# A change to a kernel

A Trainium2 kernel in raw Bass. Each change is traced through the code before it is run; then its result is given, and at the end why.

## The inputs

From the reference program:

~~~python
D_MODEL = 1024
BATCH = 1
SEQ = 512
DEPTH = 2
GRID_W = 64
CTX_LEN = 256
N_MOD = 9
D_FF = 2816
MACARON = 0.5
A_HEADS = 8
QK_NOPE = 64
QK_ROPE = 32
V_DIM = 64
Q_RANK = 384
KV_RANK = 256
A_WIDTH = A_HEADS * V_DIM
ATTN_SCALE = 1.0 / math.sqrt(QK_NOPE + QK_ROPE)
ROPE_BASE = 10000.0
Q_BLOCK = 128
CHUNK = 128
B_GROUPS = 4
B_GROUP_CH = 128
B_WIDTH = B_GROUPS * B_GROUP_CH
OFF_KV = Q_RANK
OFF_KR = Q_RANK + KV_RANK
OFF_B = OFF_KR + QK_ROPE
IN_E = OFF_B + 2 * B_WIDTH
CONV_W = 31
LN_EPS = 1e-5
RMS_EPS = 1e-6
ALPHA = (2 * DEPTH) ** 0.25
BETA = (8 * DEPTH) ** -0.25
N_EVEN = (DEPTH + 1) // 2
N_ODD = DEPTH // 2
_first_inputs = first_inputs
_narrow_inputs = first_inputs
DEPTH_2 = 1
GLA_HEADS = 4
GLA_DK = 128
GLA_DV = 128
GLA_RANK = 16
GLA_TAU = 16.0
GLA_CHUNK = 16
DIL_PATTERNS = ((128, 1), (512, 4), (2048, 16))
DIL_GROUPS = 3
DIL_HEADS = 4
DIL_DH = 128
DIL_BLOCK = 128
N_GROUPS = 4
EXPERTS_PER_GROUP = 8
N_EXPERTS = N_GROUPS * EXPERTS_PER_GROUP
TOP_K = 2
def setup_inputs(seed=0):
    out = dict(first_inputs(seed))
    for name, value in second_inputs(seed + 1).items():
        if name != "x":
            out[name + "_2"] = value
    return out
def setup_inputs(seed=0):
    import zlib
    import numpy as np
    out = dict(_drawn_inputs(seed))
    spreads = {}
    factors = {'gla_out_norm_g_2': 3.579,
     'dil_q_norm_g_2': 8.0,
     'dil_k_norm_g_2': 8.0,
     'b_branch_gate_2': 8.0,
     'b_router_group_2': 6.793,
     'b_router_expert_2': 6.36,
     'norm2_g_2': 2.827}
    for name, (base, spread) in spreads.items():
        noise = np.random.default_rng([zlib.crc32(name.encode()), seed]).standard_normal(out[name].shape)
        drawn = base * np.exp(spread * noise) if base else spread * noise
        out[name] = jnp.asarray(drawn.astype(out[name].dtype))
    for name, factor in factors.items():
        out[name] = (out[name] * factor).astype(out[name].dtype)
    return out
~~~

## The kernel

This version passes the check below. Parts that the changes do not touch are left out, as marked.

~~~python
import math
from contextlib import ExitStack
import concourse.bass as bass
from concourse import mybir
P = 128
ACT = mybir.ActivationFunctionType
ALU = mybir.AluOpType
AXX = mybir.AxisListType.X
F32 = mybir.dt.float32
F32R = mybir.dt.float32r
U32 = mybir.dt.uint32
I32 = mybir.dt.int32
D = 1024
KD = D // P
S = 512
# ... lines 16 to 25 left out
HEADS = 8
# ... lines 27 to 38 left out
EXPERTS = 32
# ... lines 40 to 42 left out
SLOTS = 4
# ... lines 44 to 86 left out
class WeightRing:
# ... lines 88 to 90 left out
        self.used = {}
    def plan(self, bodies, tail, source, per=SLOTS):
        self.sections.append((self.total, per, bodies, tail, source))
        self.total += per * bodies + tail
    def _load(self, sp, n, i, r):
        base, per, _, _, source = self.sections[n]
# ... lines 97 to 100 left out
        elif base + per * i + r >= SLOTS:
            before = base + per * i + r - SLOTS
# ... lines 103 to 110 left out
        for n, (base, per, bodies, tail, _) in enumerate(self.sections):
# ... lines 112 to 129 left out
    def ahead(self, sp, *used):
# ... lines 131 to 133 left out
        base, per, bodies, tail, _ = self.sections[self.entered - 1]
# ... lines 135 to 170 left out
def plan_weights(k):
# ... lines 172 to 227 left out
    def merge(view, i, r):
# ... lines 229 to 247 left out
def load_and_modulate(k, chosen, gate_rows):
    nc, a, W = k.nc, k.a, k.weights
    NT = T0 // P
    with ExitStack() as st:
# ... lines 252 to 275 left out
        def _(sp):
            for name in FIRST:
                sp.dma_start(vec[COLUMN[name]:COLUMN[name] + KD, 0, :], k.flat[name]).then_inc(s_first, 16)
            sp.dma_start(k.ident[:], a["k_ident"]).then_inc(s_con, 16)
# ... lines 280 to 283 left out
        def _(pool):
            pool.memset(k.ones[:], 1.0).then_inc(s_clear, 1)
# ... lines 286 to 301 left out
        def _(pe):
# ... lines 303 to 324 left out
            pe.transpose(half(6)[:, 512 - 2 * KD:512], vec[0:2 * KD, 0, :], k.ident[0:2 * KD, 0:2 * KD]).then_inc(s_vt, 1)
# ... lines 326 to 378 left out
        def _(dve):
# ... lines 380 to 410 left out
            dve.wait_ge(s_vc, 2)
# ... lines 412 to 417 stand in the diff
        for at, width in halves:
# ... lines 419 to 421 left out
def ffn_stage(k, name, l, s, idx, segments, extra=None, norm=None, gate=None):
    nc, W = k.nc, k.weights
    T = sum(n for _, _, n in segments)
# ... lines 425 to 428 left out
    with ExitStack() as st:
# ... lines 430 to 447 left out
        G, U, Y = k.PS[0:2], k.PS[2:4], k.PS[0:2]
        CREDIT = 2
        @block.sync
        def _(sp):
            def used(first, n):
# ... lines 453 to 466 left out
        def _(pe):
# ... lines 468 to 513 left out
            def columns(i, n, steps):
                before = sum(extras_of(n, extra)[:steps[0]])
                for q in range(before, before + sum(extras_of(n, extra)[c] for c in steps)):
                    pe.wait_ge(s_acc, i * (A * KD * conds) + (q + 1) * KD * conds)
                    for half in range(2):
                        j = i * (2 * A) + (2 * (extra.first + q) + half)
                        for w in range(conds):
                            out = cols[:, j:j + 1, w] if isinstance(j, int) else cols[:, bass.ds(j, 1), w]
                            ins = pe.matmul(out, acc[:, q % slots, w, half * P:(half + 1) * P], k.ones[:, 0:1], start=True, stop=True)
                    ins.then_inc(s_col, 1)
            if gate:
                chosen, rows = gate
# ... lines 526 to 531 stand in the diff
        @block.scalar
        def _(act):
# ... lines 534 to 537 left out
            def group(i, n, last=False):
                for c in range(n + 4):
                    if c < n:
                        for b in range(2):
                            f = 2 * (c // 2) + b
                            if c % 2 == 0:
# ... lines 544 to 546 left out
                                act.activation(tmp[:, b, :], G[b][:, 0:T], ACT.Silu).then_inc(s_silu, 1)
# ... lines 548 to 569 left out
        def _(dve):
# ... lines 571 to 576 left out
            def group(i, n, last=False):
                for c in range(n + 4):
                    for b in range(2):
# ... lines 580 to 589 left out
                        elif c % 2:
                            dve.wait_ge(s_silu, i * FG + (f + 1))
                            dve.wait_ge(s_tile, i * (2 * CH) + (2 * c + b + 1))
                            dve.tensor_tensor(tmp[:, b, :], tmp[:, b, :], U[b][:, 0:T], ALU.mult).then_inc(s_mul, 1)
                            dve.wait_ge(s_fhi, i * FG + (f + 1))
                            dve.tensor_tensor(f_lo[:, f, :], tmp[:, b, :], f_hi[:, f, :].bitcast(F32), ALU.subtract).then_inc(s_flo, 1)
                    before = sum(extras_of(n, extra)[:c])
# ... lines 597 to 661 left out
class Boundary:
    def __init__(self, k, st, name, ledger, columns, bufs, operand, keeps=True, **changed):
# ... lines 664 to 668 left out
        self.base = dict(ledger.done)
# ... lines 670 to 675 stand in the diff
    def wait(self, eng, what, n, u):
# ... lines 677 to 679 left out
    def wait_added(self, eng, n, u):
        self.wait(eng, "added", n, u)
    def wait_columns(self, eng):
        eng.wait_ge(self.ledger.cols, self.nth)
    def bank(self, u, m):
        r = 4 * u + m % 3
        return self.k.PS[r // 2][:, 512 * (r % 2):512 * (r % 2) + HALF]
# ... lines 687 to 690 left out
        return self.source[:, kk, HALF * u:HALF * u + HALF]
# ... lines 692 to 700 stand in the diff
        self.wait(act, "centred", kk + 1, u)
# ... lines 702 to 720 left out
    def dve_centre(self, dve, u, kk):
        if kk == 0:
            self.wait(dve, "mean", 1, u)
# ... lines 724 to 730 left out
    def dve_rs(self, dve, u):
        self.wait(dve, "var", 1, u)
# ... lines 733 to 791 left out
class Activated(Boundary):
# ... lines 793 to 795 left out
    def wait_added(self, eng, n, u):
        eng.wait_ge(self.finished, n)
# ... lines 798 to 806 left out
    def act_square(self, act, u, kk):
        self.wait(act, "centred", kk + 1, u)
        if u and kk == 0:
            self.wait(act, "var", 1, 0)
        self.inc(act.activation(self.sq[:, kk, :], self.x(u, kk), ACT.Square), "squared", u)
    def dve_rs(self, dve, u):
        self.wait(dve, "var", 1, u)
# ... lines 814 to 829 left out
        self.inc(dve.tensor_tensor(self.h_lo[:, kk, at], self.z[:, kk % 4, :], self.h_hi[:, kk, at].bitcast(F32), ALU.subtract), "lo", u)
class Twice(Boundary):
# ... lines 832 to 841 left out
    def act_square(self, act, u, kk):
        if u and kk == 0:
            self.wait(act, "var", 2, 0)
# ... lines 845 to 856 left out
    def dve_rs_again(self, dve, u):
        self.wait(dve, "var", 2, u)
# ... lines 859 to 881 left out
class Opening:
    def region(self, w, c):
        return w[:, SLOT * (c % 2):SLOT * (c % 2) + SLOT]
    def pe_head(self, pe, nb, during):
        k = self.k
        for u in range(2):
            for c in range(2):
                hi, lo = (wide(self.region(w, c)) for w in (self.w_hi, self.w_lo))
# ... lines 890 to 895 stand in the diff
                        bank = k.PS[2 * c + b][:, 512 * u:512 * u + HALF]
# ... lines 897 to 901 left out
class Ffn(Opening):
# ... lines 903 to 916 left out
        self.loads = 2 + FGS * self.per + len(group_loads(FREST, extra))
# ... lines 918 to 929 left out
    def sync(self, sp):
        def used(first, n):
# ... lines 932 to 938 left out
    def pe_columns(self, pe, i, n, steps):
        before = sum(extras_of(n, self.extra)[:steps[0]])
# ... lines 941 to 956 left out
    def pe_chunk(self, pe, i, n, c, x_ready=None):
        k = self.k
        G, U, Y = k.PS[0:2], k.PS[2:4], k.PS[0:2]
        pe.wait_ge(self.s_lo, i * CH + (c + 1))
        rows = KD if c < n else n
        hi, lo = (wide(self.region(w, c), 256, rows) for w in (self.w_hi, self.w_lo))
        x_hi, x_lo = (self.h_hi, self.h_lo) if c < n else (self.f_hi, self.f_lo)
        bank = (Y if c >= n else U if c % 2 else G)
# ... lines 965 to 1026 left out
    def act_gate(self, act, i, c, halves=False):
        k = self.k
        for b in range(2):
            f = 2 * (c // 2) + b
            tmp = self.tmp[:, b, :]
            if c % 2 == 0:
# ... lines 1033 to 1035 left out
                G = by_bank(k.PS[b]) if halves else k.PS[b][:, 0:S]
                act.activation(split_halves(tmp) if halves else tmp, G, ACT.Silu).then_inc(self.s_silu, 1)
# ... lines 1038 to 1040 left out
    def act_group(self, act, i, n, last=False, first=False, tail=False):
# ... lines 1042 to 1069 left out
    def dve_gate(self, dve, i, c, halves=False):
        k = self.k
        for b in range(2):
# ... lines 1073 to 1076 left out
            cut, U = (split_halves(tmp), by_bank(k.PS[2 + b])) if halves else (tmp, k.PS[2 + b][:, 0:S])
# ... lines 1078 to 1089 left out
    def dve_modulation(self, dve, i, n, c):
        before = sum(extras_of(n, self.extra)[:c])
# ... lines 1092 to 1105 left out
    def dve_group(self, dve, i, n, last=False, first=False, tail=False, between=lambda c: None):
# ... lines 1107 to 1134 left out
class Projection:
# ... lines 1136 to 1140 left out
        self.loads = 4
    PIECES = 2
# ... lines 1143 to 1150 left out
    def bank(self, nb, u, x):
        return self.k.PS[0][:, 512 * x + HALF * u:512 * x + HALF * u + HALF] if x < 2 else nb.bank(u, x)
# ... lines 1153 to 1160 left out
    def dve_first(self, dve, x):
# ... lines 1162 to 1173 left out
        hi, lo = (wide(self.region(w, 0)) for w in (self.w_hi, self.w_lo))
# ... lines 1175 to 1203 left out
class Convolution(Opening):
    def __init__(self, k, st, name, bufs, base, Y, out, tmp, diag):
# ... lines 1206 to 1210 left out
        self.s_diag, self.s_tap, self.s_acc, self.s_out = sem("diagonals"), sem("taps"), sem("sums"), sem("convolved")
        self.loads = 8
# ... lines 1213 to 1228 left out
        hi, lo = (wide(self.region(w, c)) for w in (self.w_hi, self.w_lo))
# ... lines 1230 to 1237 left out
    def bank(self, m):
        return self.k.PS[m % 4][:, 512:1024]
    def pe_taps(self, pe, m):
# ... lines 1241 to 1243 left out
        if m >= 4:
            pe.wait_ge(self.s_out, m - 3)
# ... lines 1246 to 1249 left out
    def act_diagonals(self, act, upto):
        for n in range(self.n_diag, upto):
# ... lines 1252 to 1254 left out
            act.activation(self.diag[:, n % 8, :], self.k.ident[:], ACT.Copy, scale=self.wdw((n - self.first_diag[m]) * KD + m)).then_inc(self.s_diag, 1)
# ... lines 1256 to 1300 left out
    def dve_taps(self, dve, q, during):
# ... lines 1302 to 1305 left out
        last = {}
        for step in range(TAPS - min(ON_PE[m] for m in pair)):
            for m in pair:
# ... lines 1309 to 1314 left out
                else:
                    dve.wait_ge(self.s_acc, last[m])
# ... lines 1317 to 1322 left out
    def dve_out(self, dve, tiles):
        for m in tiles:
            dve.wait_ge(self.s_tap, self.first_diag[m + 1])
            dve.tensor_tensor(self.out[:, m, 0:S], self.bank(m), self.out[:, m, 0:S], ALU.add).then_inc(self.s_out, 1)
# ... lines 1327 to 1344 left out
class Halves:
# ... lines 1346 to 1351 left out
        self.loads = 4
# ... lines 1353 to 1367 left out
    def pe_half(self, pe, before, nb, u, during):
        for j, c in enumerate(self.ORDER[u]):
            pe.wait_ge(self.s_lo[c], 1)
            hi, lo = (wide(self.region(part, c)) for part in range(2))
            def step(b, kk):
# ... lines 1373 to 1375 left out
                if kk == KD - 1:
# ... lines 1377 to 1382 stand in the diff
                    step(1, kk)
# ... lines 1384 to 1392 left out
class Gates(Opening):
    def __init__(self, k, st, name, bufs, base, out):
# ... lines 1395 to 1397 left out
        self.s_hi, self.s_lo, self.s_tile, self.s_out = sem("weights_hi"), sem("weights_lo"), sem("tiles"), sem("gates")
        self.loads = 2
# ... lines 1400 to 1408 left out
    def act_out(self, act):
        for m in range(4):
            act.wait_ge(self.s_tile, m + 1)
            act.activation(split_halves(self.out[:, m, :]), by_bank(self.k.PS[m]), ACT.Silu).then_inc(self.s_out, 1)
        act.wait_ge(self.s_out, 4)
def centre_and_square(dve, nb, u, during=lambda kk: None):
# ... lines 1415 to 1420 left out
def scale_and_split(dve, nb, u, during=lambda kk: None):
# ... lines 1422 to 1428 left out
    def __init__(self, nb, gate, order, bank, following, first=0, done=None, free=(4, 6), sums=(3, 4, 1), adds=None):
        self.nb, self.gate, self.order, self.bank, self.following, self.first = nb, gate, order, bank, following, first
# ... lines 1431 to 1456 left out
        nb, following = self.nb, self.following
# ... lines 1458 to 1473 left out
        nb, m = self.nb, self.order[u][x]
# ... lines 1475 to 1510 left out
        nb = self.nb
# ... lines 1512 to 1520 left out
        nb, following = self.nb, self.following
# ... lines 1522 to 1541 left out
        nb, following = self.nb, self.following
# ... lines 1543 to 1564 left out
        self.nb, self.following, self.after, self.order = nb, following, after, [list(range(KD))] * 2
# ... lines 1566 to 1581 left out
        nb = self.nb
# ... lines 1583 to 1595 left out
        nb, after = self.nb, self.after
# ... lines 1597 to 1612 left out
def trunk(k, room, operand, gates):
    nc, W = k.nc, k.weights
    with ExitStack() as st:
# ... lines 1616 to 1623 left out
        def base(stage):
            at.append(at[-1] + stage.loads)
            return stage
        of_col = lambda n, first=0: k.col[:, COLUMN[n] + first:COLUMN[n] + first + KD]
        n01 = Modulated(k, st, "n01", ledger, 0, 2, 8, norm_bufs, operand)
        n02 = Modulated(k, st, "n02", ledger, 1, 0, 16, norm_bufs, operand)
# ... lines 1630 to 1636 stand in the diff
            conv_out = convolved.enter_context(nc.sbuf_tensor("trunk_convolved", [P, KD, S], F32))
            spare = [convolved.enter_context(nc.sbuf_tensor(f"trunk_spare{i}", [P, SLOT], F32R)) for i in range(2)]
# ... lines 1639 to 1647 left out
        last = base(Gates(k, st, "g_gates", in_bufs, at[-1], gates))
        cn.source, cn.finished = conv_out, conv.s_out
# ... lines 1650 to 1667 left out
        def _(pool):
# ... lines 1669 to 1673 left out
            for kk in range(KD):
                n10.pool_rescale(pool, kk)
            to_back.pool(pool)
            to_three.pool(pool)
# ... lines 1678 to 1683 stand in the diff
            def through(stage, over):
# ... lines 1685 to 1700 left out
            to_back.pe_first_half(pe)
# ... lines 1702 to 1707 stand in the diff
            out.act_first(act, 0)
# ... lines 1709 to 1714 left out
            n01.wait(act, "tiles", 2, 1)
# ... lines 1716 to 1734 left out
        def _(dve):
# ... lines 1736 to 1765 left out
            n10.wait_kept(dve)
# ... lines 1767 to 1771 left out
def running_sum(dve, k, T, m, wait_tile, done):
# ... lines 1773 to 1775 left out
    before = k.X[:, 0, 0:T] if m == 1 else k.x_sum[:, 0:T]
    dve.tensor_tensor(k.x_sum[:, 0:T], before, k.X[:, m, 0:T], ALU.add).then_inc(done, 1)
# ... lines 1778 to 1780 left out
class InputNorm:
    def __init__(self, k, st, segments, z, squares, idx):
# ... lines 1783 to 1788 left out
        (self.s_mean, self.s_cen, self.s_sq, self.s_var, self.s_rs, self.s_root, self.s_cols, self.s_z, self.s_rescaled, self.s_chain,
         self.s_acc) = (
            sem("mean"), sem("centred"), sem("squared"), sem("var"), sem("rs"), sem("root"), sem("columns"), sem("scaled"), sem("rescaled"),
            sem("chain"), sem("square_sums"))
        self.mu, self.var = k.PS[0][:, 0:T0], k.PS[1][:, 0:T0]
    BY_DVE = 4
    def steps(self):
# ... lines 1796 to 1804 stand in the diff
            if kk >= self.BY_DVE:
                ins = pe.matmul(self.var[:, S:T0], self.k.ones[:], self.sq[:, kk % 2, S:T0], start=kk == self.BY_DVE, stop=kk == KD - 1)
            ins.then_inc(self.s_var, 1)
            if kk == self.BY_DVE:
                pe.wait_ge(self.s_acc, self.BY_DVE - 1)
                pe.matmul(self.var[:, S:T0], self.k.ones[:], self.ssq, start=False, stop=False)
# ... lines 1811 to 1831 left out
        for which, _, _ in self.segments:
# ... lines 1833 to 1839 left out
    def dve_centre(self, dve):
# ... lines 1841 to 1846 left out
        dve.tensor_scalar(self.R[:], self.var, 1.0 / D, LN_EPS, ALU.mult, ALU.add).then_inc(self.s_rs, 1)
# ... lines 1848 to 1876 left out
class Parts:
# ... lines 1878 to 1882 left out
        self.loads, self.ready = [], ready or loaded
# ... lines 1884 to 1890 left out
        for n, (x, kt) in enumerate(sources):
# ... lines 1892 to 1899 left out
    def chunk(self, kt=KD, cols=256):
# ... lines 1901 to 1906 left out
        x_hi, x_lo, _ = self.rhs[0]
        kt = self.rows[chunk]
        hi, lo = (wide(w[:, chunk % 2, :], 256, kt) for w in (self.w_hi, self.w_lo))
# ... lines 1910 to 1926 left out
        x_hi, x_lo, _ = self.rhs[0]
# ... lines 1928 to 1937 left out
        x_hi, x_lo, _ = self.rhs[0]
# ... lines 1939 to 1959 left out
    PIECES = 2
    def wait_chunk(self, pe, s, chunk, kk):
        last = self.PIECES - 1
        if chunk == 0 and kk % (self.rows[0] // self.PIECES) == 0:
            pe.wait_ge(s.w_lo, kk * self.PIECES // self.rows[0] + 1)
        elif chunk and kk == 0:
            pe.wait_ge(s.w_lo, chunk + 1 + last)
# ... lines 1967 to 1970 left out
    def product(self, chunk, m, source=0, first=False, width=S):
        x_hi, x_lo, at = self.rhs[source]
        kt = self.rows[chunk]
        hi, lo = (wide(w[:, chunk % 2, :], 256, kt) for w in (self.w_hi, self.w_lo))
        def pe_part(pe, bank, s):
            for kk in range(kt):
                self.wait_chunk(pe, s, chunk, kk)
                if first and source == 0 and self.loads:
# ... lines 1979 to 1983 left out
                ins = split_product(pe, bank, hi[:, kk, m * P:(m + 1) * P], lo[:, kk, m * P:(m + 1) * P],
# ... lines 1985 to 1991 stand in the diff
    by_dve = [j for j, job in enumerate(jobs) if job.dve]
# ... lines 1993 to 1995 left out
    with ExitStack() as st:
# ... lines 1997 to 2000 left out
        if parts:
            s.x_hi, s.x_lo, s.w_hi, s.w_lo = sem("x_hi"), sem("x_lo"), sem("w_hi"), sem("w_lo")
            s.x_loads = [sem(f"x_load{n}") for n in range(len(parts.loads) // 2)]
# ... lines 2004 to 2041 left out
        def _(sp):
# ... lines 2043 to 2048 left out
            elif used:
                k.weights.ahead(sp, *[(lambda i, r, u=u: (s.out, u[SLOTS * i + r])) for u in used])
        @block.tensor
        def _(pe):
            if loads and pe_needs_loads:
                pe.wait_ge(s.load, 16 * len(loads))
            def bank_free(pe, j):
                if j >= banks:
                    if jobs[j - banks].dve:
                        pe.wait_ge(s.dve, count(by_dve, j - banks))
                    else:
# ... lines 2060 to 2065 stand in the diff
                if tail and j == 1:
# ... lines 2067 to 2072 stand in the diff
                chunk_hi(act, 0)
                if norm:
# ... lines 2075 to 2078 left out
                if tail:
                    tail.act_logs(act)
# ... lines 2081 to 2086 left out
            for j, job in enumerate(jobs):
                if tail and j == 0:
                    act.wait_ge(tail.s_done, ST)
# ... lines 2090 to 2159 left out
def even_mixer(k, room):
    nc, a = k.nc, k.a
    BOTH = [(0, 0, S), (1, S, C)]
    with ExitStack() as st:
# ... lines 2164 to 2174 left out
        later = [(g, a["e_sgu_g"].partition_broadcast(P), s_sgu), (b, a["e_sgu_b"].partition_broadcast(P), s_sgu),
# ... lines 2176 to 2178 left out
        with ExitStack() as inner:
# ... lines 2180 to 2251 left out
            for m in range(4):
# ... lines 2253 to 2259 stand in the diff
        with ExitStack() as heads:
            sb = lambda n, shape: heads.enter_context(nc.sbuf_tensor(n, shape, F32))
            QT, KT = sb("QT", [P, HEADS, S]), sb("KT", [P, HEADS, T0])
            V = heads.enter_context(nc.sbuf_tensor("V", [P, T0 // P, HEADS, 2 * VD], F32R))
            even_heads(k, QT, KT, V, AB, CQ, CKV, KR, UT, VT, WS, BS, rope, swap, s_heads)
            latent_attention(k, QT, KT, V, AB, *PT)
def even_heads(k, QT, KT, V, AB, CQ, CKV, KR, UT, VT, WS, BS, rope, swap, loaded):
    nc, a = k.nc, k.a
    QUAD = HEADS // 2
    with ExitStack() as st:
        sb = lambda n, shape: st.enter_context(nc.sbuf_tensor(n, shape, F32))
        WST, t1, QR = sb("WST", [P, 4, P]), sb("rot", [P, 2, S]), sb("q_rope", [P, 2, S])
        jobs = []
# ... lines 2273 to 2278 left out
        def swap_key(pe, bank, s):
            pe.wait_ge(loaded, 64)
            return pe.matmul(bank[NOPE:QK, 0:S], swap[NOPE:QK, NOPE:QK], KR[NOPE:QK, 0, 0:S], start=True, stop=True)
        jobs.append(Job(swap_key, dve=rotate(KR[NOPE:QK, 0, 0:S], NOPE, QK, 0)))
# ... lines 2283 to 2340 left out
        jobs.append(Job(turn, act=lambda act, bank, s: act.activation(WST[:].rearrange("p g i -> p (g i)"), bank[:, 0:512], ACT.Copy)))
# ... lines 2342 to 2354 left out
        def spread(pool, s):
            pool.wait_ge(s.dve, 1)
# ... lines 2357 to 2363 stand in the diff
    N = NK * HEADS
    with ExitStack() as st:
# ... lines 2366 to 2374 left out
        T = lambda n: k.PS[2][:, 512 * (n % 2):512 * (n % 2) + 512]
# ... lines 2376 to 2378 left out
        def _(pe):
            def scores(n):
# ... lines 2381 to 2384 left out
                    ins = pe.matmul(k.PS[n % 2][:, at:at + w], QT[0:QK, h, q * P:(q + 1) * P], KT[0:QK, h, at:at + w], start=True, stop=True)
# ... lines 2386 to 2391 stand in the diff
                if n >= 2:
                    pe.wait_ge(s_lo, n - 1)
                for q in range(4):
                    ins = pe.transpose(T(n)[:, q * P:(q + 1) * P], Pr(4 * h + q)[:, kt * P:(kt + 1) * P], k.ident[:])
                ins.then_inc(s_t, 1)
            def pv(n):
# ... lines 2398 to 2408 left out
                else:
# ... lines 2410 to 2415 stand in the diff
                h, kt = divmod(n, NK)
                if kt < 4 and h + 1 < HEADS:
                    scores(4 * h + 4 + kt)
                if n < N:
# ... lines 2420 to 2425 stand in the diff
                dve.wait_ge(s_sc, n + 1)
# ... lines 2427 to 2499 left out
def second_block(k, room, out, stop):
    nc = k.nc
    k.h_dram = [nc.dram_tensor(f"normed_input{i}", (P, KD, S), F32R).ap() for i in range(2)]
    with ExitStack() as st:
        R, OG = (room[:, at:at + GH * S].rearrange("p (h t) -> p h t", h=GH) for at in (0, GH * S))
        with ExitStack() as early:
            alibi_room = early.enter_context(nc.sbuf_tensor("alibi_room", [P, 2 * KD * S], F32))
        with ExitStack() as inner:
            operand = [inner.enter_context(nc.sbuf_tensor(f"operand_{n}", [P, KD, S], F32R)) for n in ("hi", "lo")]
# ... lines 2509 to 2512 left out
            tail = ScanTail(k, OG)
# ... lines 2514 to 2533 left out
class Decays:
# ... lines 2535 to 2538 left out
        self.before = {g: sb(f"decay_before_in_{g}", [P, N]) for g in self.LEVELS}
        self.behind = {g: sb(f"decay_behind_in_{g}", [P, N]) for g in self.LEVELS}
# ... lines 2541 to 2544 left out
    def dve_products(self, dve, link, Z):
# ... lines 2546 to 2552 left out
        for g in self.LEVELS[1:]:
            half = self.whole[g // 2][:].rearrange("p (n u) -> p n u", u=2)
            spread = lambda u: half[:, :, u:u + 1].broadcast_to([P, GH * NCH // g, g // 2])
            before, behind = ([cut(x[m], g) for m in (g // 2, g)] for x in (self.before, self.behind))
# ... lines 2557 to 2566 left out
def linear_attention(k, operand, R, OG, tail):
    nc, a = k.nc, k.a
    with ExitStack() as st:
# ... lines 2570 to 2579 left out
        with ExitStack() as inner:
# ... lines 2581 to 2626 left out
            def levels(h):
                def dve_part(dve, bank, s):
# ... lines 2629 to 2636 left out
                    for g, q, kk in ((2, q_pair, k_pair), (4, q_quad, k_quad)):
                        tokens = lambda x: x.rearrange("p (n c i) -> p n c i", c=g, i=GC)
                        among = lambda x, u: x.rearrange("p (n u c i) -> p n u c i", u=2, c=g, i=GC)[:, :, u, :, :]
                        dve.tensor_tensor(tokens(q[:, h, :]), among(Q[:, h, :], 1), decays.of(decays.before[g], h, g, 1), ALU.mult)
                        ins = dve.tensor_tensor(tokens(kk[:, h, :]), among(KE[:, h, :], 0), decays.of(decays.behind[g], h, g, 0), ALU.mult)
                    return ins
                return dve_part
            for of_act, of_dve in ((query, summed), (key, levels)):
                for h in range(GH):
                    if h % 2 == 0:
# ... lines 2647 to 2653 stand in the diff
                                 (masks[:], a["k_chunk_masks"].rearrange("w p q -> p w q"))],
                          later_loads=[(kept.bitcast(F32), part[:].bitcast(F32), s_kept) for kept, part in zip(k.h_dram, operand)])
        gla_scan(k, dict(near=(Q, K), behind=KE, pair=(q_pair, k_pair), quad=(q_quad, k_quad), tile=(Z, E)), V, decays.whole[8], masks, R, OG, tail)
# ... lines 2657 to 2687 left out
def gla_scan(k, parts, V, of_tile, masks, R, OG, tail):
# ... lines 2689 to 2691 left out
    with ExitStack() as st:
# ... lines 2693 to 2695 left out
        tail.first = sb("first_roots", [P, 2, GH, P])
# ... lines 2697 to 2699 left out
        s_sq, s_sum, s_ln, s_gated = sem("squared"), tail.s_sum, tail.s_ln, tail.s_gated
# ... lines 2701 to 2706 left out
        (q_near, k_near), behind, (q_pair, k_pair), (q_quad, k_quad), (q_tile, k_tile) = (
            parts[n] for n in ("near", "behind", "pair", "quad", "tile"))
        heads = lambda x, t: x[:, :, tok(t)]
        @block.tensor
        def _(pe):
# ... lines 2712 to 2746 left out
            def sums(t):
# ... lines 2748 to 2750 left out
                pe.matmul(tail.sums(t), k.ones[:], sq[:, t % 2, :, :].rearrange("p h t -> p (h t)"), start=True, stop=True).then_inc(s_sum, 1)
# ... lines 2752 to 2815 left out
def dilated_projection(k, operand, dil, tail):
    nc, a = k.nc, k.a
    w = a["w_in_2"][0]
    with ExitStack() as st:
        sb = lambda n, shape: st.enter_context(nc.sbuf_tensor(n, shape, F32))
        parts = Parts(k, st, "d_in", ready=operand)
# ... lines 2822 to 2825 left out
        jobs, summed, scaled = [], [], []
# ... lines 2827 to 2862 left out
        for g in range(GROUPS):
            for dst, name in ((dil["q"], "dil_q_norm_g_2"), (dil["k"], "dil_k_norm_g_2")):
                for m in range(4):
# ... lines 2866 to 2871 left out
                    pending = now
# ... lines 2873 to 2879 stand in the diff
    N = GH * ST
# ... lines 2881 to 2884 left out
    with ExitStack() as st:
# ... lines 2886 to 2900 left out
        T = lambda j: k.PS[2][:, 512 * (j % 2):512 * (j % 2) + 512]
        O = lambda n: k.PS[3][:, 512 * (n % 2):512 * (n % 2) + P]
        @block.tensor
        def _(pe):
            def scores(n):
# ... lines 2906 to 2911 stand in the diff
                    pe.matmul(B(j)[:, 0:kn * P], dil["q"][g * GH + h][:, t * P:(t + 1) * P], dil["k"][g * GH + h][:, k0 * P:(k0 + kn) * P],
                              start=True, stop=True).then_inc(s_sc, 1)
            def turn(n, c):
# ... lines 2915 to 2920 left out
                for i in range(len(part)):
                    ins = pe.transpose(T(j)[:, i * P:(i + 1) * P], SC[:, n % 3, (4 * c + i) * P:(4 * c + i + 1) * P], k.ident[:])
                ins.then_inc(s_t, 1)
            def output(n, c):
# ... lines 2925 to 2928 left out
                for i, (g, kt) in enumerate(tiles[t][4 * c:4 * c + 4]):
                    x = 4 * c + i
                    ins = pe.matmul(O(n), dil["v"][:, g, kt, h * P:(h + 1) * P], PT[:, n % 2, x * P:(x + 1) * P],
# ... lines 2932 to 2937 stand in the diff
                if n + 2 < N:
# ... lines 2939 to 2941 left out
                for c in range(max(turns, outputs)):
                    if c < turns:
# ... lines 2944 to 2949 stand in the diff
            dve.tensor_scalar(rqs[:], rqs[:], P ** -0.5, None, ALU.mult).then_inc(s_rq, 1)
# ... lines 2951 to 3017 left out
def merge_branches(k, OG, OA, MX):
    nc = k.nc
    b = norm_columns(k, "b_branch_gate_2")
    with ExitStack() as st:
        sb = lambda n, shape: st.enter_context(nc.sbuf_tensor(n, shape, F32))
        G, t1 = sb("branch_gates", [P, 2, 2, S]), sb("branch_tmp", [P, 2, S])
        parts = Parts(k, st, "merge", (OG, GH), (OA, GH), loaded=k.h_dram)
        jobs, gate_job = [], {}
        for c in range(4):
            pair = (2 * c, 2 * c + 1)
            for x in range(2):
                w = parts.chunk()
                for m in pair:
                    def gate(act, bank, s, m=m, x=x):
                        if m >= 2:
                            act.wait_ge(s.dve, 4 * (m // 2 - 1) + m % 2 + 2 * x + 1)
                        return act.activation(G[:, m % 2, x, :], bank[:, 0:S], ACT.Sigmoid, bias=b(KD * x + m))
                    gate_job[m, x] = len(jobs)
                    jobs.append(Job(parts.product(w, m % 2, first=m == 0 and x == 0), act=gate, chunk=w))
            for x in range(2):
                w = parts.chunk(GH)
                for m in pair:
                    def mix(dve, bank, s, m=m, x=x):
                        dve.wait_ge(s.act, s.acts_before(gate_job[m, x]))
                        if x == 0:
                            return dve.tensor_tensor(MX[:, m, :], bank[:, 0:S], G[:, m % 2, 0, :], ALU.mult)
# ... lines 3044 to 3050 stand in the diff
    k.rows_dram = nc.dram_tensor("normed_rows", (S, D), F32).ap()
# ... lines 3052 to 3074 left out
def project_and_route(k, MX, XR, XG, gates, last_gates, pairs, ids, tokens):
# ... lines 3076 to 3078 left out
    with ExitStack() as st:
# ... lines 3080 to 3084 left out
        before, eid, gid = sb("rt_before", [P, P]), sb("rt_expert_ids", [P, EXPERTS]), sb("rt_gid", [P, EXPERTS])
# ... lines 3086 to 3092 left out
        hot, both, sel = sb("rt_hot", [P, 2, ST, EXPERTS]), sb("rt_both", [P, ST, EXPERTS]), sb("rt_sel", [P, 2, ST, EXPERTS])
# ... lines 3094 to 3102 left out
        s_whi, s_wlo, s_xhi, s_xlo, s_out, s_add, s_xg, s_sq, s_sum, s_ss, s_var, s_root, s_rt = (
# ... lines 3104 to 3110 left out
        bank = lambda m: k.PS[m % 4][:, 0:512]
# ... lines 3112 to 3115 left out
        PIECES = 2
        pieces = lambda n: [slice(SLOT * x // PIECES, SLOT * (x + 1) // PIECES) for x in range(PIECES)] if n == 0 else [slice(0, SLOT)]
        @block.sync
        def _(sp):
# ... lines 3120 to 3123 left out
            sp.dma_start(before[:], a["k_before"]).then_inc(s_ld, 16)
# ... lines 3125 to 3135 left out
        def _(pe):
            def logits(m):
                if m == 0:
                    pe.wait_ge(s_ld, 16 * 7)
                pe.wait_ge(s_xg, m + 1)
# ... lines 3141 to 3146 stand in the diff
                if m >= 4:
                    pe.wait_ge(s_add, m - 3)
# ... lines 3149 to 3155 left out
                ins.then_inc(s_out, 1)
# ... lines 3157 to 3190 left out
        def _(act):
            def chunk_hi(n):
                raw = W.take(act)
                if n >= 2:
                    act.wait_ge(s_out, 2 * n - 2)
# ... lines 3196 to 3228 left out
        def _(dve):
# ... lines 3230 to 3245 left out
            for m in range(KD):
                dve.wait_ge(s_out, m + 1)
# ... lines 3248 to 3344 left out
def experts(k, XR, XG, pairs, ids, tokens, gates, last_gates, out):
    nc = k.nc
    raw, landed = k.raw, k.raw_landed
    with ExitStack() as st:
# ... lines 3349 to 3375 left out
        XP, G, U, Y, HP = k.PS[0], k.PS[1][:, 0:512], k.PS[1][:, 512:1024], k.PS[2], k.PS[3][:, 0:512]
# ... lines 3377 to 3381 left out
        def _(sp):
            def loads(m, u, chunks):
# ... lines 3384 to 3449 left out
        def _(pe):
# ... lines 3451 to 3488 left out
            def step(m, u, more=True):
# ... lines 3490 to 3499 left out
                up(U, m, u, UP[0])
                up(U, m, u, UP[1], 1 if more else 3)
            for j in range(2 * ST):
                t, half = divmod(j, 2)
                for c in range(4):
                    ins = pe.transpose(XRT(j)[:, c * P:(c + 1) * P], k.X[:, 4 * half + c, t * P:(t + 1) * P], k.ident[:])
                ins.then_inc(s_xr, 1)
# ... lines 3507 to 3516 stand in the diff
            with pe.Fori(0, n) as m:
                step(m, 1)
# ... lines 3519 to 3524 stand in the diff
            for t in range(ST):
# ... lines 3526 to 3531 left out
        def _(act):
# ... lines 3533 to 3539 left out
            def turned_x(m, u):
# ... lines 3541 to 3543 left out
                act.activation(x_hi[:, u % 2, :, :], XP[:].rearrange("p (k s) -> p k s", k=KD), ACT.Copy).then_inc(s_xh, 1)
            def silu(m, u):
# ... lines 3546 to 3548 left out
                act.activation(SL[:], G, ACT.Silu).then_inc(s_silu, 1)
# ... lines 3550 to 3594 left out
        def _(dve):
# ... lines 3596 to 3604 left out
            def hidden(m, u):
# ... lines 3606 to 3610 left out
                dve.tensor_tensor(HE[:].rearrange("p (f q) -> p q f", f=4), by_rows(SL[:]), by_rows(U), ALU.mult).then_inc(s_he, 1)
# ... lines 3612 to 3675 left out
def build(nc, a, out, stop=None):
# ... lines 3677 to 3686 left out
    for name, _ in VECTORS:
        if name not in k.flat:
            k.flat[name] = flat(a[name], "o (k p) -> (o k) p")
    with ExitStack() as st:
        sb = lambda n, shape, dt=F32: st.enter_context(nc.sbuf_tensor(n, shape, dt))
        k.ident, k.ones = sb("ident", [P, P]), sb("ones", [P, P])
# ... lines 3693 to 3701 left out
        k.PS = [st.enter_context(nc.psum_tensor(f"banks{i}", [P, 1024], F32)) for i in range(4)]
# ... lines 3703 to 3751 left out
    parts = [x[..., :first], x[..., first:]]
# ... lines 3753 to 3770 left out
~~~

## The check

Each version is built for the chip and then run in the instruction-level simulator with its race detector on. The run must end, and the outputs must be finite and agree with the reference within bounds. A version can fail by a data race, a semaphore race, a deadlock, NaN or inf, wrong values, a read of memory that it has not written, or a refusal by the build. The simulator fills memory that was never written with NaN and refuses most reads of bytes that still belong to an earlier tile. The race detector takes semaphore waits and drains, with what follows from them, as order. Queue order serves between TensorE's matmuls and transposes, except in the row-tile case below; on another engine it does not order a compute instruction's write after an earlier compute instruction's read, whatever the distance. It also counts as data races, when nothing orders them, two engines on one PSUM bank and 32-partition quadrant, reads included; two matmuls from different row tiles of one tiling mode into one bank and quadrant; and two Pool instructions in which different Q7 cores both read or both write the same 16 partitions, the cores being counted from each operand's start partition. A wait on an engine's compute instruction covers its earlier compute instructions. Most reads of SBUF or PSUM bytes last written under another tensor's name are refused, padding included.

## Change 1, to the kernel above

~~~diff
--- before.py
+++ after.py
@@ -412,6 +412,11 @@
             finish_modulation(dve, link, k.mod[0], cols, k.b_mod(0), 0, 2, 2)
             dve.wait_ge(s_done, 2 * FIRST_MOD)
             link(dve.tensor_copy(gate_rows[:, 512:1024], half(5)))
+def idle_products(k, pe, bank, n):
+    for _ in range(n):
+        pe.matmul(bank[:, 0:P], k.ident[:], k.ones[:], start=True, stop=True)
+def unread(k):
+    return k.PS[2][:, 7 * P:]
 def split_product(pe, bank, w_hi, w_lo, x_hi, x_lo, halves, start, stop):
     passes = ((w_hi, x_hi), (w_hi, x_lo), (w_lo, x_hi))
     for n, (w, x) in enumerate(passes):
@@ -526,6 +531,7 @@
                 for m in range(KD):
                     ins = pe.matmul(cols[:, 8 * (idx + 2) + m, :], rows[0:34, m * P:(m + 1) * P], chosen[0:34, :], start=True, stop=True)
                 ins.then_inc(s_gcol, 1)
+            idle_products(k, pe, G[0], 6)
             with pe.Fori(0, FGS) as i:
                 group(i, FG)
             group(FGS, FREST)
@@ -670,6 +676,7 @@
         for n, count in STEPS.items():
             ledger.done[n] += changed.get(n, count)
         ledger.norms += 1
+        self.idle = dict(mean=0, var=0, lo=(0, 0))
         self.nth = ledger.norms
         self.kept_before = ledger.n_kept
         ledger.n_kept += KD if keeps else 0
@@ -692,9 +699,14 @@
     def half(self, u):
         return slice(HALF * u, HALF * u + HALF)
     def pe_mean(self, pe, u):
+        if u == 0 and self.idle["mean"]:
+            self.wait_added(pe, KD - 2, u)
+            idle_products(self.k, pe, self.bank(u, 2), self.idle["mean"])
         self.wait(pe, "summed", KD - 1, u)
         self.inc(pe.matmul(self.sums(u)[0], self.k.ones[:], self.k.x_sum[:, self.half(u)], start=True, stop=True), "mean", u)
     def pe_var(self, pe, u):
+        if u == 0:
+            idle_products(self.k, pe, self.bank(u, 0), self.idle["var"])
         self.wait(pe, "acc", KD - 1, u)
         self.inc(pe.matmul(self.sums(u)[1], self.k.ones[:], self.ssq, start=True, stop=True), "var", u)
     def act_square(self, act, u, kk):
@@ -890,6 +902,8 @@
                 at = nb.half(u)
                 pe.wait_ge(self.s_lo, c + 1)
                 nb.wait_added(pe, KD, u if c == 0 else 1)
+                if c == 0:
+                    idle_products(k, pe, k.PS[0][:, 512 * u:], nb.idle["lo"][u])
                 for kk in range(KD):
                     nb.wait(pe, "lo", kk + 1, u)
                     for b in range(2):
@@ -1377,6 +1391,7 @@
                     nb.inc(ins, "tiles", u)
             if j == 0:
                 before.wait_added(pe, KD, u)
+                idle_products(nb.k, pe, nb.bank(u, 0), before.idle["lo"][u])
                 for kk in range(KD):
                     before.wait(pe, "lo", kk + 1, u)
                     step(0, kk)
@@ -1630,7 +1645,13 @@
         n10 = Modulated(k, st, "n10", ledger, 1, 1, 24, norm_bufs, operand, of_col("o_b_out"))
         cn = Activated(k, st, "c_n", ledger, (of_col("o_ln_g"), of_col("o_ln_b")), norm_bufs, operand)
         n11 = Modulated(k, st, "n11", ledger, 1, 2, 32, norm_bufs, operand)
+        for n in (n01, n02, n10):
+            n.idle["var"] = 6
+        n10.idle["lo"] = (4, 0)
+        cn.idle["lo"] = (20, 0)
+        n11.idle.update(mean=5, lo=(4, 0))
         n12 = Twice(k, st, "n12", ledger, (of_col("ln_g", 40), of_col("ln_b", 40)), norm_columns(k, "norm1_g_2"), norm_bufs, operand)
+        n12.idle["lo"] = (20, 15)
         with ExitStack() as hidden:
             f_hi, f_lo = (hidden.enter_context(nc.sbuf_tensor(f"trunk_{n}", [P, FG, S], F32R)) for n in ("hidden_hi", "hidden_lo"))
         with ExitStack() as convolved:
@@ -1678,6 +1699,7 @@
             to_last.pool_sums(pool)
         @block.tensor
         def _(pe):
+            idle_products(k, pe, k.PS[0], 14)
             out.pe_first(pe, n01)
             out.pe_rest(pe, n01, lambda u, x, kk: to_one.pe_in_tail(pe, u, x, kk))
             to_one.pe_head(pe)
@@ -1702,6 +1724,8 @@
             to_back.pe_second_half(pe)
             to_three.pe_head(pe)
             through(three, to_last)
+            pe.wait_ge(last.s_out, 1)
+            idle_products(k, pe, k.PS[0], 5)
         @block.scalar
         def _(act):
             out.act_x(act, 0)
@@ -1796,9 +1820,11 @@
         return [(*segment, kk) for segment in self.segments for kk in range(KD)]
     def pe(self, pe):
         halves = ((0, S), (S, C))
+        idle_products(self.k, pe, unread(self.k), 5)
         for at, n in halves:
             ins = pe.matmul(self.mu[:, at:at + n], self.k.ones[:], self.k.x_sum[:, at:at + n], start=True, stop=True)
         ins.then_inc(self.s_mean, 1)
+        idle_products(self.k, pe, unread(self.k), 13)
         for kk in range(KD):
             pe.wait_ge(self.s_sq, kk + 1)
             ins = pe.matmul(self.var[:, 0:S], self.k.ones[:], self.sq[:, kk % 2, 0:S], start=kk == 0, stop=kk == KD - 1)
@@ -1985,7 +2011,7 @@
                                     x_hi[:, kk, :], x_lo[:, kk, :], self.halves(width), kk == 0, kk == kt - 1)
             return ins
         return pe_part
-def product_stage(k, name, jobs, used=(), pool=None, dve_first=None, dve_last=None, loads=(), pe_needs_loads=True, parts=None, later_loads=(), tail=None):
+def product_stage(k, name, jobs, used=(), pool=None, dve_first=None, dve_last=None, loads=(), pe_needs_loads=True, parts=None, later_loads=(), tail=None, ahead=0, behind=0):
     nc = k.nc
     banks = 4
     by_act = [j for j, job in enumerate(jobs) if job.act]
@@ -2060,6 +2086,7 @@
                         pe.wait_ge(s.act, count(by_act, j - banks))
             if norm:
                 norm.pe(pe)
+            idle_products(k, pe, unread(k), ahead)
             s.bank_free, s.bank = bank_free, lambda j: k.PS[j % banks]
             for j, job in enumerate(jobs):
                 bank_free(pe, j)
@@ -2067,6 +2094,9 @@
                     tail.pe_banks_free(pe)
                 s.now = j
                 job.pe(pe, k.PS[j % banks], s).then_inc(s.out, 1)
+            if behind:
+                bank_free(pe, len(jobs))
+                idle_products(k, pe, s.bank(len(jobs)), behind)
         @block.scalar
         def _(act):
             if parts:
@@ -2253,7 +2283,7 @@
                 if m % 2 == 0:
                     w = parts.chunk()
                 jobs.append(Job(parts.product(w, m % 2), chunk=w, act=gelu(m), dve=(statistics, centred, gained, shifted)[m]))
-            product_stage(k, "e_in", jobs, used=[0, 3, 5], parts=parts, later_loads=later)
+            product_stage(k, "e_in", jobs, used=[0, 3, 5], parts=parts, later_loads=later, ahead=26, behind=5)
         outer = st.enter_context(ExitStack())
         sb = lambda n, shape: outer.enter_context(nc.sbuf_tensor(n, shape, F32))
         AB = room[:, 0:KD * S].rearrange("p (k t) -> p k t", k=KD)
@@ -2357,7 +2387,7 @@
             for h in range(HEADS):
                 pool.tensor_copy(KT[NOPE:QK, h, :], KR[NOPE:QK, 0, :])
         product_stage(k, "e_heads", jobs, used=[[after_first, after_q], [after_kv]], pool=spread,
-                      dve_first=lambda dve, s: dve.wait_ge(loaded, 64))
+                      dve_first=lambda dve, s: dve.wait_ge(loaded, 64), ahead=4, behind=5)
 def latent_attention(k, QT, KT, V, AB, P_hi, P_lo):
     nc = k.nc
     NK = T0 // P
@@ -2386,6 +2416,8 @@
                 ins.then_inc(s_sc, 1)
             def turn(n):
                 h, kt = divmod(n, NK)
+                if kt == 0 and h in (0, HEADS - 1):
+                    idle_products(k, pe, unread(k) if h == 0 else k.PS[0][:, 7 * P:], 5)
                 if kt == 0:
                     pe.wait_ge(s_pa, 2 * h + 2)
                     pe.wait_ge(s_pd, 2 * h + 2)
@@ -2410,6 +2442,7 @@
                     low()
                     ins = high()
                 ins.then_inc(s_pv, 1)
+            idle_products(k, pe, unread(k), 4)
             for q in range(4):
                 scores(q)
             for n in range(N + LAG):
@@ -2420,6 +2453,7 @@
                     turn(n)
                 if n >= LAG:
                     pv(n - LAG)
+            idle_products(k, pe, k.PS[0][:, 7 * P:], 4)
         @block.vector
         def _(dve):
             def top(n):
@@ -2647,7 +2681,7 @@
                         w = parts.chunk()
                     jobs.append(Job(parts.product(w, h % 2), chunk=w, act=of_act(h), dve=of_dve(h)))
             jobs += parts.token_jobs(lambda t: None, lambda t: lambda act, bank, s: act.activation(V[:, t, :], bank[:, 0:S], ACT.Copy))
-            product_stage(k, "g_in", jobs, used=[0, 1, 5], parts=parts, pe_needs_loads=False,
+            product_stage(k, "g_in", jobs, used=[0, 1, 5], parts=parts, pe_needs_loads=False, ahead=6,
                           dve_first=lambda dve, s: decays.dve_prepare(dve),
                           dve_last=lambda dve, s: dve.wait_ge(s_kept, 32),
                           loads=[(WA[0:GC, :], a["w_gla_a2_2"][0]), (reset[:], a["k_reset"]),
@@ -2873,7 +2907,7 @@
                     i += 1
             jobs += parts.token_jobs(lambda t, g=g: lambda dve, bank, s: dve.tensor_copy(dil["v"][:, g, t, :], bank[:, 0:S]))
         norm(*pending)
-        product_stage(k, "d_in", jobs, used=[0, 4, 6, 10, 12, 16], parts=parts, tail=tail)
+        product_stage(k, "d_in", jobs, used=[0, 4, 6, 10, 12, 16], parts=parts, tail=tail, ahead=5, behind=5)
 ALIBI = GROUPS * GH * S
 def dilated_scores(k, dil, shared, OA):
     nc = k.nc
@@ -2906,6 +2940,8 @@
                 h, t = divmod(n, ST)
                 for g in range(GROUPS):
                     j = GROUPS * n + g
+                    if j == 4:
+                        idle_products(k, pe, unread(k), 5)
                     if j >= 4:
                         pe.wait_ge(s_bias, j - 3)
                     k0, kn = keys[t][g][0], len(keys[t][g])
@@ -2932,6 +2968,7 @@
                                     start=x == 0, stop=x == len(tiles[t]) - 1)
                 if c == lumps[t] - 1:
                     ins.then_inc(s_o, 1)
+            idle_products(k, pe, unread(k), 5)
             scores(0)
             scores(1)
             for n in range(N + 1):
@@ -2944,6 +2981,7 @@
                         turn(n, c)
                     if c < outputs:
                         output(n - 1, c)
+            idle_products(k, pe, unread(k), 4)
         @block.vector
         def _(dve):
             dve.wait_ge(s_root, 2)
@@ -3044,7 +3082,7 @@
                         s.link(dve, dve.tensor_tensor(t1[:, m % 2, :], bank[:, 0:S], G[:, m % 2, 1, :], ALU.mult))
                         return dve.tensor_tensor(MX[:, m, :], t1[:, m % 2, :], MX[:, m, :], ALU.add)
                     jobs.append(Job(parts.product(w, m % 2, 1 + x, first=m == 0), dve=mix, chunk=w))
-        product_stage(k, "merge", jobs, used=[0], parts=parts)
+        product_stage(k, "merge", jobs, used=[0], parts=parts, ahead=26, behind=5)
 EMPTY = 1 << 15
 def mixture(k, MX, out):
     nc, a = k.nc, k.a
@@ -3141,6 +3179,7 @@
                 ins = pe.matmul(LOGITS, WR[:, m, :], MX[:, m, :], start=m == 0, stop=m == KD - 1)
                 if m == KD - 1:
                     ins.then_inc(s_lg, 1)
+            idle_products(k, pe, bank(0), 14)
             for m in range(KD):
                 if m:
                     pe.wait_ge(s_wlo, m // 2 + PIECES)
@@ -3507,10 +3546,12 @@
             pe.wait_ge(s_xra, ST)
             pe.wait_ge(s_xrd, ST)
             turn_x(0, 0)
+            idle_products(k, pe, G, 20)
             pe.wait_ge(s_xl, 1)
             up(G, 0, 0, GATE[0])
             up(G, 0, 0, GATE[1], 3)
             turn_x(0, 1)
+            idle_products(k, pe, U, 12)
             up(U, 0, 0, UP[0])
             up(U, 0, 0, UP[1])
             n = last_pair(pe)
@@ -3519,6 +3560,7 @@
                 step(m, 2)
             step(n, 1, more=False)
             turn_h(n, 2)
+            idle_products(k, pe, XP, 11)
             down(n, 2, DOWN[0])
             down(n, 2, DOWN[1])
             pe.wait_ge(s_hot, 1)
~~~

### Trace

1. Hunks in order.
- `idle_products`: n fp32 matmuls `ident.T @ ones` into `bank[:, 0:P]`, start and stop set, no semaphore. `unread` is `PS[2][:, 896:]`, in the upper bank of PS[2].
- `ffn_stage`: 6 into `G[0]` = PS[0] lower bank, after the gate columns.
- `Boundary`: `idle` counts; `pe_mean` writes `bank(0,2)`, `pe_var` writes `bank(0,0)`.
- `Opening.pe_head`: PS[0] at column 512u. `pe_half`: `nb.bank(u,0)`.
- `trunk`: sets counts; 14 into PS[0] at the start; 5 at the end behind `last.s_out >= 1`.
- `InputNorm.pe`: 5 and 13 into `unread`.
- `product_stage`: `ahead` into `unread`, `behind` into `s.bank(len(jobs))`; callers e_in, e_heads, g_in, d_in, merge.
- `latent_attention`: `unread` at the start and at h=0; PS[0][:, 896:] at h=7 and at the end.
- `dilated_scores`: `unread` at the start, at j=4, at the end.
- `project_and_route`: 14 into `bank(0)`. `experts`: G, U, XP.

2. Operands. Output [128,128] fp32 in PSUM, inside one bank: 896+128 = 1024. `ident` and `ones` are [P,P] fp32 SBUF, written in `load_and_modulate`, an earlier block. No increment is added, so no count shifts. The Trainium skill, "PSUM — Partial Sum Buffer", states that a first matmul clears the written-bits of the whole bank and that two engines on one bank and quadrant collide even on disjoint columns. Each site therefore needs three tests: live data, an open group, an unordered ACT or DVE access.

3. Boundary banks. r = 4u + m%3: `bank(0,0)` is PS[0] lower, `bank(0,2)` PS[1] lower, `bank(1,0)` PS[2] lower. `pe_mean` (n11 only) waits `wait_added(pe, 6, 0)`. For tiles in order 0..7, `bank(0,2)` holds m=2 and m=5; six additions cover m=5, and m=6, 7 sit in banks r=0, 1. `pe_var` follows the wait `summed >= 7`, which needs tile 7 added and so covers m=6, the last user of `bank(0,0)`. The orders and `sums(u)` are left out.

4. `pe_head` and `pe_half`. The idle write in `pe_head` lands in `k.PS[0][:, 512*u:...]`, the bank the real product (c=0, b=0) opens next with its own start. It stands after `nb.wait_added(pe, KD, u)` but before `wait lo >= 1`. For cn, `wait_added` is `conv.s_out >= 8`; u=0 writes PS[0] lower while the banks of `Convolution.bank` are upper halves, all read out. For n12, u=1 writes PS[0] upper, r=1, drained by the u=0 additions. Whether a mean or variance sum lives there is decided by lines 687 to 690, left out.

5. Trunk end. `act_out` increments `s_out` after reading `by_bank(PS[0])` for m=0; `pe.wait_ge(last.s_out, 1)` orders the write after it. Reads for m=1..3 touch PS[1..3]. Closed by that wait.

6. `InputNorm.pe`. `mu` is PS[0], `var` PS[1]; the idle writes go to PS[2] upper, which job 6 first uses later on the same queue. With e_in, `ahead=26` also precedes job 6. `behind` calls `bank_free(pe, len(jobs))`, which waits for the reader of job len-4, the last user of that bank.

7. d_in with `tail`. `ahead=5` precedes `tail.pe_banks_free` at j=1, while ACT still runs `act_logs` on the tail's sums. If `tail.sums(t)` lay in PS[2] upper the write would clash; its definition is left out.

8. `latent_attention`, NK=6, N=48. Start: `unread` before any `T(n)` use. At n=0, `turn(0)` writes `unread`, in T(1)'s bank, before T(1) is first written. At n=42 (h=7) h+1 < 8 fails, so no new scores are issued; the write goes to PS[0] upper, which held columns 512:768 of even scores. Has the last even tile, scores(30), been read? It was issued at n=38; the idle stands before `pe.wait_ge(s_pa, 16)` and `s_pd`. Scores(31), at n=39, need wait only for readers of 29 in PS[1]. Turns 39 to 41 wait `s_lo >= n-1`, up to 40. With `N + LAG` pipelining, the DVE copy for T(39) plausibly follows the maximum of 30, but the ACT read of 30 is ordered only through the ACT queue, lines 2427 to 2499, left out. This is the thinnest spot so far. The final write follows `s_pa, s_pd >= 16` from turn(42), which cover all score reads.

9. `dilated_scores`, N=16, T(j) = PS[2] halves, O in PS[3], B(j) four banks, by the `j - 3` wait, which leaves PS[0] and PS[1]. Start: nothing has touched PS[2]. j=4 is n=1, g=1, inside `scores(1)`, issued before `turn(0, 0)`: PS[2] is still untouched. End: the write follows `output(15, c)`, which reads `PT`, the copy of T; its wait on those copies (lines 2925 to 2928, left out) is needed for the matmul itself and covers the last reads of both T halves.

10. `project_and_route`. `bank(0)` is PS[0] lower, written next by m=0 with a start. The idle skips only the weight and input waits of m=0. `logits(m)` waits on `s_xg`, so it runs later than the first product; an upper-bank `LOGITS` is untouched either way.

11. `experts`. G idle stands after `s_xra, s_xrd >= ST`, so the `XRT` reads are done; `up(G,0,0,...)` follows. U idle writes PS[1] upper while silu may read G in PS[1] lower: different banks. The last one writes XP lower after `step(n,1,more=False)` and `turn_h(n,2)`. The last `turn_x` is (n-1,3), the block (n,1); its readers produce `x_hi` and `x_lo`, and the up products for (n,1) wait on `s_xl`, as `pe.wait_ge(s_xl, 1)` does for (0,0). `turn_h(n,2)` needs hidden(n,1), which follows those products, so XP is drained.

12. `ffn_stage`. G[0] is written after the gate-column matmuls; `cols` cannot be PS[0] if group 0 writes it at once. A norm's mean in PS[0] would be exposed, since the idle precedes the first input waits; lines 468 to 513 are left out. At trunk start PS[0] lower is `Projection.bank(x=0)`, written next.

13. Weighing. No printed line shows live data overwritten, an open group cleared, or a count moved; deadlock and build refusal have no support. The riskiest visible new access is the trunk-end write, closed by `pe.wait_ge(last.s_out, 1)`, and the `behind` write, closed by `bank_free`. Open on unprinted lines are, among others, the h=7 write (step 8), the d_in tail (step 7) and the ffn start (step 12); any failure there would be a PSUM bank race. The forecast is a pass, with that race as the alternative.

Verdict before the run: it passes the check (chance of passing: 62 in 100).

### Result

The version passed the check. It also gave the right result on a Trainium2 chip.

## Why change 1 passed

A near version failed with a data race:

~~~text
PsumBankConflict: PSUM bank conflict (core 0): Activation READ(banks2) and the earlier PE WRITE(banks2) both use PSUM bank 5, partitions 0-31, and nothing orders them: the earlier instruction is PE instruction #11549 and engine Activation is only synchronized with PE instructions through #11541.
Prior Instruction I-15519 :  PE Matmult out=[dt.float32@banks2_set+896:[[1024, 128], [1, 128]]] in=[dt.float32@ones_set:[[128, 128], [1, 128]], dt.float32@ident_set:[[128, 128], [1, 128]]] start_tensor_calc=True stop_tensor_calc=True tile_size=(128, 128) tile_position=(0, 0) 
[cut]
~~~

From that version to this one:

~~~diff
--- before.py
+++ after.py
@@ -1725,5 +1725,6 @@
             to_three.pe_head(pe)
             through(three, to_last)
-            idle_products(k, pe, unread(k), 5)
+            pe.wait_ge(last.s_out, 1)
+            idle_products(k, pe, k.PS[0], 5)
         @block.scalar
         def _(act):
~~~

The idle matmuls add no increment, and where printed the next real product opens the bank with its own start. The risk is another engine on the same bank at the same time. The Trainium skill, "PSUM — Partial Sum Buffer", states that two engines on one bank and quadrant collide even on disjoint columns; the message applies the same rule.

The tightest place is the end of the PE stream in `trunk`, where `Gates.act_out` is still reading `by_bank(self.k.PS[m])` for m = 0 to 3. The near version wrote `unread(k)` there with no wait: `banks2_set+896`, bank 5, the upper half of `PS[2]`. The message names that PE write and an Activation read of `banks2`, likely `act_out` at m = 2. That read waits only on `act.wait_ge(self.s_tile, m + 1)`, which covers TensorE's instructions only up to its own tile: ACT is synchronized through #11541, and the write is #11549.

This version writes `k.PS[0]` behind `pe.wait_ge(last.s_out, 1)`. The first increment of `s_out` comes from the activation that reads `PS[0]`, so the write follows that read. The remaining reads use `PS[1]` to `PS[3]`. That one wait would not have covered `PS[2]`, which needs a count of 3.

The near version on a chip: not run.

The trace in hindsight. Step 5 decided it: it closed the trunk-end write with `pe.wait_ge(last.s_out, 1)` and noted that the later reads touch `PS[1..3]`, which is where the near version failed. Step 13 named the same line as closing the riskiest visible access.

Steps 3, 4, 7, 8, 9, 11 and 12 rested partly on left-out lines or guesses: the tile orders and `sums(u)`, `tail.sums(t)`, the place of `B(j)`, the score readers, the waits in `experts` and `ffn_stage`. The pass settles three open doubts for the race detector: the h=7 write, the d_in tail and the ffn start raised no conflict. The ordering lines themselves remain unprinted.

To carry over. When filler matmuls are added to keep TensorE busy, list for each site which ScalarE or VectorE accesses may still be pending on the target bank, whatever the columns, and find the wait whose count covers that bank's last reader. A region that is unread in one stage can lie in a bank being read in another.
